# A change to a kernel

A Trainium2 kernel in raw Bass. Each change is traced through the code before it is run; then its result is given, and at the end why.

## The inputs

From the reference program:

~~~python
D_MODEL = 1024
BATCH = 1
SEQ = 256
DEPTH = 2
N_MIXERS = 2
N_SUBLAYERS = 3
ATTN_HEADS = 8
ATTN_HEAD_DIM = D_MODEL // (2 * ATTN_HEADS)
ATTN_V_DIM = 2 * ATTN_HEAD_DIM
Q_BLOCK = 128
NUM_BUCKETS = 32
MAX_DISTANCE = 128
HGRN_EXPAND = 128
HGRN_HEADS = D_MODEL // HGRN_EXPAND
HGRN_FORGET_DIM = HGRN_HEADS * HGRN_EXPAND
HGRN_HEAD_V = D_MODEL // HGRN_HEADS
HGRN_CHUNK = 64
D_FF = 2816
N_ATTN_LAYERS = (DEPTH + 1) // 2
N_HGRN_LAYERS = DEPTH // 2
EPS = 1e-6
N_ATTN_LAYERS_2 = (DEPTH + 1) // 2
N_CONV_LAYERS = DEPTH // 2
RMS_EPS = 1e-6
HEAD_DIM = 64
N_Q_HEADS = D_MODEL // HEAD_DIM
N_KV_HEADS = 4
GROUP = N_Q_HEADS // N_KV_HEADS
WINDOW = 128
ROT_DIM = HEAD_DIM // 4
ROPE_THETA = 500000.0
QKV_DIM = (N_Q_HEADS + 2 * N_KV_HEADS) * HEAD_DIM
NEG_INF = -1e30
CONV_WIDTH = 3
PEER_HEADS = 8
N_KEYS = 128
N_EXPERTS = N_KEYS * N_KEYS
PEER_TOPK = 16
QUERY_DIM = 256
QUERY_HALF = QUERY_DIM // 2
TOKEN_BLOCK = 128
_drawn_inputs = setup_inputs
def setup_inputs(seed=0):
    out = dict(first_inputs(seed))
    for name, value in second_inputs(seed + 1).items():
        if name != "x":
            out[name + "_2"] = value
    return out
def setup_inputs(seed=0):
    import zlib
    import numpy as np
    out = dict(_drawn_inputs(seed))
    spreads = {}
    factors = {'norm_g': 3.098,
     'attn_q_gain': 8.0,
     'attn_k_gain': 8.0,
     'attn_subln_gain': 5.699,
     'hgrn_out_gain': 8.0,
     'norm_ffn_2': 19.325,
     'attn_q_norm_2': 4.54,
     'attn_k_norm_2': 3.767,
     'attn_sinks_2': 34.984}
    for name, (base, spread) in spreads.items():
        noise = np.random.default_rng([zlib.crc32(name.encode()), seed]).standard_normal(out[name].shape)
        drawn = base * np.exp(spread * noise) if base else spread * noise
        out[name] = jnp.asarray(drawn.astype(out[name].dtype))
    for name, factor in factors.items():
        out[name] = (out[name] * factor).astype(out[name].dtype)
    return out
~~~

## The kernel

This version passes the check below. Parts that the changes do not touch are left out, as marked.

~~~python
import itertools
import math
from contextlib import ExitStack
import concourse.bass as bass
import numpy as np
from concourse import mybir
from concourse.alu_op_type import AluOpType as ALU
ACT = mybir.ActivationFunctionType
F32, F32R = mybir.dt.float32, mybir.dt.float32r
U32 = mybir.dt.uint32
BF16 = mybir.dt.bfloat16
F16 = mybir.dt.float16
AX = mybir.AxisListType
P = 128
T = 256
# ... lines 16 to 22 left out
CHUNK = 16
SLOTS = 4
NORMS = 10
HEADS = 8
EXP_J = 64
# ... lines 28 to 33 left out
COPIES = P // FEW
FEW_STEPS = HEADS * TOPK // COPIES
# ... lines 36 to 42 stand in the diff
MOD_PLAN = {("ffn_in", 0): (1, 0, 11), ("ffn_down", 0): (1, 0, 7), ("attn", 0): (2, 0, 3), ("ffn_in", 1): (1, 0, 11),
            ("ffn_down", 1): (1, 0, 7), ("ffn_in", 2): (1, 0, 11), ("ffn_down", 2): (1, 0, 7), ("ffn_in", 3): (1, 2, 4)}
RAW_PAIRS = 2
def raw_pairs(ph):
    return ph.pairs if ph.kind in ("swa", "query", "conv") else RAW_PAIRS
# ... lines 48 to 76 left out
class Phase:
    def __init__(self, kind, pair0, pairs, tiles, evac0, evacs, index, rp0=0):
        self.kind, self.pair0, self.pairs, self.tiles = kind, pair0, pairs, tiles
        self.evac0, self.evacs, self.index, self.rp0 = evac0, evacs, index, rp0
    def part(self, a, n):
        return Phase(self.kind, self.pair0 + a, n, self.tiles, self.evac0, self.evacs, self.index, a)
def stream_plan():
    ffn = lambda q: [("ffn_in", 11, CHUNK, 22, q), ("ffn_down", 8, KF // 2, 0, q)]
    rows = ffn(0) + [("attn", 6, CHUNK, 8, 0), ("out", 2, CHUNK, 0, 0)] + ffn(1) + ffn(2)
    rows += [("hgrn", 8, CHUNK, 12, 0), ("out", 2, CHUNK, 0, 1)] + ffn(3)
    rows += [("swa", 3, CHUNK, 6, 0), ("out", 2, CHUNK, 0, 2)]
    peer = lambda l: [("query", 4, CHUNK, 8, l)] + [(kind, HALF_CHUNKS // 2, CHUNK, 0, 2 * l + g)
                                                    for kind in ("expert_u", "expert_v") for g in range(P // EXP_J)]
    rows += peer(0) + [("conv", 6, CHUNK, 12, 0), ("out", 2, CHUNK, 0, 3)] + peer(1)
    plan, pair, evac = {}, 0, 1
    for kind, pairs, tiles, evacs, index in rows:
        plan[(kind, index)] = Phase(kind, pair, pairs, tiles, evac, evacs, index)
        pair += pairs
# ... lines 95 to 103 left out
def mods_by(plan, kind, index):
    return modulation_plan(plan)[(kind, index)][2] + 2 * MOD_PLAN[(kind, index)][2]
def pairs_of(eng, ph):
    first, end, rp0 = ph.pair0, ph.pair0 + ph.pairs, ph.rp0
    at = first
# ... lines 109 to 120 left out
def opened(eng, ph):
    first, n = MOD_PLAN.get((ph.kind, ph.index), (0, 0, ph.pairs))[1:]
    begin = 1 if (ph.kind, ph.index) == ("ffn_in", 0) else raw_pairs(ph)
    few = first + n
    cuts = [0, begin, few, ph.pairs] if ph.kind == "ffn_in" and few < ph.pairs else [0, begin, ph.pairs]
# ... lines 126 to 137 stand in the diff
    adds = lambda c: min(FEW_STEPS, max(c - DOTS - 2, 0))
    return range(FEW_STEPS + adds(m), FEW_STEPS + adds(m + 1))
def beyond_plan(ph, rp):
    first, n = MOD_PLAN[(ph.kind, ph.index)][1:]
    return not first <= rp < first + n if isinstance(rp, int) else ph.kind == "ffn_in" and first + n < ph.pairs
def each_pair(ph):
    for rp in range(ph.pairs):
        pair = ph.pair0 + rp
        yield ph.rp0 + rp, pair, pair % 2, pair // 2
def build(nc, x, cols, const, pick, lvmask, rel, bucket, c_row, ada, ffn_in, ffn_down, attn, out_w, hgrn, swa, conv,
# ... lines 148 to 150 left out
    phase_at = {ph.pair0: ph for ph in plan.values()}
# ... lines 152 to 156 left out
    with ExitStack() as ctx:
# ... lines 158 to 167 left out
        raw = at("raw", [P, SLOTS, CHUNK * P], F32, 0)
        w_lo = at("w_lo", [P, SLOTS, CHUNK * P], F32R, 0)
        w_hi = at("w_hi", [P, SLOTS, CHUNK * P], F32R, 32 * KB)
# ... lines 171 to 229 left out
        M = 184 * KB
# ... lines 231 to 263 left out
        route = at("route", [P, 3, T], F32, M + 20 * KB)
# ... lines 265 to 309 left out
        mz = psum("mz", [P, 4, 512])
# ... lines 311 to 318 left out
        hi_ready, lo_ready = sem("hi_ready"), sem("lo_ready")
# ... lines 320 to 351 left out
        best_d, best_e, rt_src, rt_mm, rt_cp = sem("best_d"), sem("best_e"), sem("rt_src"), sem("rt_mm"), sem("rt_cp")
# ... lines 353 to 362 left out
        few_in, lo_shared = sem("few_in"), sem("lo_shared")
# ... lines 364 to 384 left out
        def _(sp):
# ... lines 386 to 389 left out
            def first_weights(j):
                sp.dma_start(raw[:, j, 0:CHUNK * P], ffn_in[0][j]).then_inc(landed[j], 16)
# ... lines 392 to 401 left out
            sp.dma_start(raw[:, 2, 0:CHUNK * P], ffn_in[0][2]).then_inc(landed[2], 16)
            for s in range(MOD_STEPS - 2, MOD_STEPS):
                first_mods_in(s)
            sp.dma_start(raw[:, 3, 0:CHUNK * P], ffn_in[0][3]).then_inc(landed[3], 16)
# ... lines 406 to 408 left out
            def weights(ph, after=None):
                n = ph.tiles * P
                for rp, pair, half, lap in pairs_of(sp, ph):
                    for j in range(2):
# ... lines 413 to 415 left out
                        src = source[ph.kind][ph.index]
                        sp.dma_start(raw[:, 2 * half + j, 0:n], src[bass.ds(2 * rp + j, 1)]).then_inc(landed[2 * half + j], 16)
                    if after:
                        after(rp, half)
            def spill(l, rp):
# ... lines 421 to 427 stand in the diff
            def fetch(rp):
# ... lines 429 to 432 left out
            for ph in plan.values():
                l = ph.index // 2
                if ph.kind == "expert_u" and ph.index % 2:
                    for rp in range(ph.pairs):
# ... lines 437 to 439 left out
                elif ph.kind == "expert_v" and ph.index % 2 == 0:
                    for rp in range(2):
                        weights(ph.part(rp, 1))
                        spill(l, ph.pairs - 2 + rp)
# ... lines 444 to 450 left out
                elif ph.kind == "expert_v":
                    for rp in range(ph.pairs):
                        weights(ph.part(rp, 1))
                        if RING - 1 <= rp < ph.pairs - 1:
                            sp.wait_ge(ws_lo, HALF_CHUNKS * (2 * l + 1) + 2 * (rp + 1 - RING) + 2)
                            fetch(rp + 1)
                elif ph.pair0 == 0:
                    sp.wait_ge(bias_row, 1)
                    sp.dma_start(bias_dram, bias_sb[:]).then_inc(bias_out, 16)
                    weights(ph.part(2, ph.pairs - 2))
                elif ph.kind == "swa":
                    weights(ph.part(0, 1))
                    sp.dma_start(pick_sb[:], pick).then_inc(pick_in, 16)
                    weights(ph.part(1, ph.pairs - 1))
# ... lines 465 to 472 left out
        def _(pe):
# ... lines 474 to 494 left out
            def tile_product(outp, slot, tile0, rhs, k0, kn, last_k, wait_k=None):
                for k in range(kn):
# ... lines 497 to 499 left out
                    mm(outp, w_hi[:, slot, a:a + P], rhs[:, k0 + k].rearrange("p a t -> p (a t)"),
                       start=(k0 + k == 0), stop=False, skip_group_check=True)
                    last = mm(outp[:, 0:T], w_lo[:, slot, a:a + P], rhs[:, k0 + k, 0, :],
                              start=False, stop=(k0 + k == last_k), skip_group_check=True)
                return last
            def raw_part(n, outp, slot, tile0, k):
# ... lines 506 to 512 left out
            def raw_pair(ph, n):
                pair, half = ph.pair0, ph.pair0 % 2
                x0 = KD * (n - 1)
                def part(j, t, k):
                    return raw_part(n, pp[:, j, t], 2 * half + j, t * KD, k)
# ... lines 518 to 576 left out
                pe.wait_ge(lo_ready, 2 * pair + 2)
# ... lines 578 to 591 left out
            def first_pair(ph, n):
                pair, half = ph.pair0, ph.pair0 % 2
                def part(j, t, k):
                    return tile_product(pp[:, j, t], 2 * half + j, t * KD + k, hs, k, 1, KD - 1)
                pe.wait_ge(evac_done, ph.evac0)
                for j in range(2):
                    pe.wait_ge(lo_ready, 2 * pair + j + 1)
# ... lines 599 to 614 left out
            def products(ph, n):
# ... lines 616 to 620 left out
                raw = raw_pairs(ph) if n else 1
                for rp, pair, half, lap in each_pair(ph.part(1, raw - 1)):
                    for j in range(2):
                        pe.wait_ge(lo_ready, 2 * pair + j + 1)
# ... lines 625 to 628 left out
                for rp, pair, half, lap in pairs_of(pe, ph.part(raw, ph.pairs - raw)):
                    for j in range(2):
                        pe.wait_ge(lo_ready, 2 * pair + j + 1)
# ... lines 632 to 643 left out
            def ffn(q, n):
# ... lines 645 to 652 left out
                for rp, pair, half, lap in each_pair(ph):
                    if rp > 1:
                        pe.wait_ge(x_done, KD * n + rp - 1)
                    for j in range(2):
                        pe.wait_ge(lo_ready, 2 * pair + j + 1)
# ... lines 658 to 730 left out
            def diff_attention(n):
# ... lines 732 to 792 left out
                for rp, pair, half, lap in each_pair(ph):
                    for j in range(2):
# ... lines 795 to 797 left out
                        elif c > 1:
                            pe.wait_ge(lo_ready, 2 * pair + j + 1)
# ... lines 800 to 868 left out
            def recurrence(n):
# ... lines 870 to 916 left out
                for rp, pair, half, lap in each_pair(ph.part(1, ph.pairs - 1)):
                    for j in range(2):
                        c = 2 * rp + j
                        pe.wait_ge(lo_ready, 2 * pair + j + 1)
# ... lines 921 to 953 left out
            def swa_attention(n):
# ... lines 955 to 1027 left out
                for rp, pair, half, lap in each_pair(ph):
                    for j in range(2):
# ... lines 1030 to 1032 left out
                        elif c > 1:
                            pe.wait_ge(lo_ready, 2 * pair + j + 1)
# ... lines 1035 to 1066 left out
            def out_product(i, n, opening=halves_first):
                ph = plan[("out", i)]
                def part(j, k):
                    if k == 0:
                        pe.wait_ge(lo_ready, 2 * ph.pair0 + j + 1)
                        if i == 0:
                            pe.wait_ge(dv_in, 3 + j)
                        if i == 1:
                            pe.wait_ge(hg_v, 3 + j)
                        if i == 3:
                            pe.wait_ge(evac_done, plan[("conv", 0)].evac0 + plan[("conv", 0)].evacs + j - 1)
                    if j == 0:
                        pe.wait_ge(mix_lo, KD * i + k + 1)
                    for t in range(2):
                        last = tile_product(pp[:, j, t], 2 * (ph.pair0 % 2) + j, t * KD + k, us, k, 1, KD - 1)
                    if k == KD - 1:
                        last.then_inc(w_used, 1)
                opening(part)
                for rp, pair, half, lap in each_pair(ph.part(1, ph.pairs - 1)):
                    for j in range(2):
                        c = 2 * rp + j
                        pe.wait_ge(lo_ready, 2 * pair + j + 1)
# ... lines 1089 to 1092 left out
                        sums(n + 1, 2 * c - 4, 2 * c - 2)
            def up(ph, q, fresh=False):
# ... lines 1095 to 1102 stand in the diff
                            pe.wait_ge(gelu_done, HALF_CHUNKS * q + n - 3)
                        for t in range(2):
                            dst = pp[:, half, j, t * T:t * T + TD]
                            for k in range(KD):
                                a = (t * KD + k) * P
                                wh, wl = w_hi[:, 2 * half + j, a:a + P], w_lo[:, 2 * half + j, a:a + P]
                                mm(dst, wh, hs[:, k, 0, FEW:T], start=(k == 0), stop=False, skip_group_check=True)
                                mm(dst, wh, hs[:, k, 1, FEW:T], start=False, stop=False, skip_group_check=True)
                                last = mm(dst, wl, hs[:, k, 0, FEW:T], start=False, stop=(k == KD - 1), skip_group_check=True)
                        last.then_inc(w_used, 1)
            def turn_routes(l):
                pe.wait_ge(rt_src, l + 1)
                pe.wait_ge(few_cp, l + 1)
                for r in range(3):
                    for tb in range(TB):
                        src = gate_n[:, tb].rearrange("p h k -> p (h k)") if r == 2 else ij_f[:, r, tb]
                        last = nc.tensor.transpose(mz[:, r // 2, ((r % 2) * 2 + tb) * P:((r % 2) * 2 + tb + 1) * P], src, ident)
                last.then_inc(rt_mm, 1)
            def up_joined(ph, l, spread):
                for rp, pair, half, lap in each_pair(ph):
# ... lines 1123 to 1129 stand in the diff
                            pe.wait_ge(gelu_done, HALF_CHUNKS * (2 * l + 1) - 2 + 2 * j)
                        else:
                            pe.wait_ge(sum_done, HALF_CHUNKS * l + n - 1)
                        for t in range(2):
                            dst = pp[:, 1 - j, t]
                            for k in range(KD):
                                a = (t * KD + k) * P
                                mm(dst[:, 0:2 * TD], w_hi[:, 2 * half + j, a:a + P], hs[:, k, :, FEW:T], start=(k == 0), stop=False,
                                   skip_group_check=True)
# ... lines 1139 to 1146 stand in the diff
                pe.wait_ge(few_made, 2 * l + 1)
                pe.wait_ge(key_cp, TB * l + 2)
# ... lines 1149 to 1157 left out
            def peer(l, n):
# ... lines 1159 to 1162 left out
                for tb in range(TB):
                    for hp in range(16):
                        bank = (pp.rearrange("p a b n -> p (a b) n") if tb == 0 else mz)[:, hp // 4]
                        last = mm(bank[:, (hp % 4) * P:(hp % 4 + 1) * P], pj[:, hp, tb * P:(tb + 1) * P], key_t[:, hp],
# ... lines 1167 to 1169 left out
                pe.wait_ge(hs_ready, h_at(n) + KD)
                ph = plan[("expert_u", 2 * l)]
# ... lines 1172 to 1178 stand in the diff
                    pe.wait_ge(og_ready, g0 + n + 1)
                    if not isinstance(n, int) or g0 + n > 1:
# ... lines 1181 to 1190 left out
                def down_tile(half, j, e, k, start):
                    a = e * D + k * P
                    acc = bank_of(k)
                    mm(acc[:, 0:2 * TD], w_hi[:, 2 * half + j, a:a + P], w_split[:, j, e].rearrange("p a t -> p (a t)"),
                       start=start, stop=False, skip_group_check=True)
                    return mm(acc[:, 0:TD], w_lo[:, 2 * half + j, a:a + P], w_split[:, j, e, 0], start=False, stop=False,
                              skip_group_check=True)
                def down_waits(q, rp, pair, j):
                    pe.wait_ge(lo_ready, 2 * pair + j + 1)
# ... lines 1200 to 1208 left out
                def down_first(ph, q):
                    pair, half = ph.pair0, ph.pair0 % 2
                    down_waits(q, 0, pair, 0)
                    pe.wait_ge(g_used, g0 + STEPS)
                    pe.wait_ge(g_copied, g0 + STEPS)
# ... lines 1214 to 1226 left out
                def down_last(ph, q):
                    pair, half = ph.pair0, ph.pair0 % 2
# ... lines 1229 to 1241 left out
                assert plan[("expert_u", 2 * l + 1)].pair0 % 2 == 1
                down_first(ph, 2 * l)
                down(ph.part(1, ph.pairs - 1), 2 * l)
                ph = plan[("expert_v", 2 * l + 1)]
                down(ph.part(0, ph.pairs - 1), 2 * l + 1)
                few_fold(l)
                down_last(ph.part(ph.pairs - 1, 1), 2 * l + 1)
# ... lines 1249 to 1270 left out
        def _(act):
            link = step_counter(act, act_step)
            f = nc.scalar.activation
            def split(pair, half, lap, tiles):
                n = tiles * P
                for j in range(2):
                    split_one(pair, half, lap, n, j)
            def split_one(pair, half, lap, n, j):
                slot = 2 * half + j
                c = 2 * pair + j
                act.wait_ge(landed[slot], 16 * (lap + 1))
                if not isinstance(c, int) or c >= SLOTS:
                    act.wait_ge(w_used, c - SLOTS + 1)
                f(w_hi[:, slot, 0:n], raw[:, slot, 0:n], ACT.Copy).then_inc(hi_ready, 1)
# ... lines 1285 to 1292 left out
            def take_cross(ph, e, j, chunks_done):
                act.wait_ge(w_used, chunks_done)
                act.wait_ge(evac_done, e - 1)
                f(cross[:, j], pp[:, j, :, T:2 * T], ACT.Copy).then_inc(cross_ready, 1)
# ... lines 1297 to 1336 left out
            def norm(n, a, ph):
# ... lines 1338 to 1348 left out
                f(inv_w[:], mz[:, 0, T:2 * T], ACT.Copy).then_inc(inv_ready, 1)
# ... lines 1350 to 1365 left out
            def ffn(q, n):
# ... lines 1367 to 1377 left out
                if q == 0:
                    act.wait_ge(bias_flip, 1)
                    f(bias_t[:].rearrange("p h t -> p (h t)"), mz.rearrange("p a n -> p (a n)"), ACT.Copy).then_inc(bias_done, 1)
# ... lines 1381 to 1391 left out
            def diff_attention():
# ... lines 1393 to 1408 left out
                def keep_values(i, j, chunks_done):
                    act.wait_ge(w_used, chunks_done)
                    f(v_tok[:, :, 2 * i * P:2 * (i + 1) * P], pp[:, j, :, 0:T], ACT.Copy).then_inc(dv_in, 1)
# ... lines 1412 to 1418 left out
                def turned(h):
# ... lines 1420 to 1422 left out
                    f(probs_d[:, h % 4], mz[:, 2, 0:384], ACT.Copy).then_inc(pt_copied, 1)
# ... lines 1424 to 1434 left out
                def high(h):
                    act.wait_ge(mix_ready, h + 1)
                    f(us[:, h, 0, :], pj[:, 8 + h], ACT.Copy).then_inc(mix_hi, 1)
                load_modulation(ph, 0, 0)
                for rp, pair, half, lap in each_pair(ph):
                    for j in range(2):
                        c = 2 * rp + j
                        done = 2 * pair + j + 1
# ... lines 1443 to 1489 left out
            def recurrence():
# ... lines 1491 to 1498 left out
                def keep_values(i, j, chunks_done):
                    act.wait_ge(w_used, chunks_done)
                    f(val_tok[:, :, 2 * i * P:2 * (i + 1) * P], pp[:, j, :, 0:T], ACT.Copy).then_inc(hg_v, 1)
# ... lines 1502 to 1505 left out
                def keep_next(g):
                    act.wait_ge(level_mm[g], LEVELS + 1)
                    f(s_next[:, 2 * g:2 * g + 2].rearrange("p h t -> p (h t)"), mz[:, g, 0:T], ACT.Copy).then_inc(kept[g], 1)
# ... lines 1509 to 1514 left out
                def high(g):
                    act.wait_ge(mix_ready, KD + 2 * g + 2)
                    f(us[:, 2 * g:2 * g + 2, 0, :], pj[:, 8 + 2 * g:10 + 2 * g], ACT.Copy).then_inc(mix_hi, 2)
                act.dma_start(masks[:], lvmask).then_inc(masks_in, 16)
                for rp, pair, half, lap in each_pair(ph):
                    for j in range(2):
                        c = 2 * rp + j
                        done = 2 * pair + j + 1
# ... lines 1523 to 1567 left out
            def swa_attention():
# ... lines 1569 to 1587 left out
                def turned(h):
# ... lines 1589 to 1592 left out
                    f(probs_t[:, b].rearrange("p (c t) -> p c t", c=2), mz[:, 0:2, 0:384], ACT.Copy).then_inc(pt_copied, 1)
                def high(h):
                    act.wait_ge(o_ready, n0 + h + 1)
                    f(us[:, h, 0, :], mz[:, 2 + h % 2, 0:T], ACT.Copy).then_inc(mix_hi, 1)
                for rp, pair, half, lap in each_pair(ph):
                    for j in range(2):
# ... lines 1599 to 1608 left out
                        if c == 3:
# ... lines 1610 to 1612 left out
                            for i in range(2):
                                half_ = slice(64 * i, 64 * i + 64)
                                last = f(v_pad[:, :, :, i, half_].rearrange("p b t d -> p (b t) d"), src[:, :, half_], ACT.Copy)
# ... lines 1616 to 1629 left out
            def short_conv():
                ph = plan[("conv", 0)]
                def high(i):
                    act.wait_ge(mix_ready, KD * 2 + 2 * i + 2)
                    f(us[:, 2 * i:2 * i + 2, 0, :], ysum[:, 2 * i:2 * i + 2], ACT.Copy).then_inc(mix_hi, 2)
                for rp, pair, half, lap in each_pair(ph):
                    for j in range(2):
                        c = 2 * rp + j
                        closing = c == 2 * ph.pairs - 1
# ... lines 1639 to 1645 left out
                        if KD < c < 2 * ph.pairs - 1:
                            high(c - KD - 1)
                high(3)
            def peer(l, n):
# ... lines 1650 to 1653 left out
                for tb in range(TB):
                    act.wait_ge(key_mm, TB * l + tb + 1)
                    src = pp.rearrange("p a b n -> p (a b) n") if tb == 0 else mz
                    f(s_keys[:, tb].rearrange("p a k -> p (a k)"), src.rearrange("p a n -> p (a n)"), ACT.Copy).then_inc(key_cp, 1)
# ... lines 1658 to 1660 left out
                def up_kept(ph):
                    for rp, pair, half, lap in pairs_of(act, ph):
                        for j in range(2):
                            split_next(ph, rp, pair, half, lap, j)
                            gelu(gate_a[:, bass.ds(4 * rp + 2 * j, 2), :], pair, half, j)
                c0 = 2 * plan[("expert_v", 2 * l)].pair0
                def high(m):
# ... lines 1668 to 1674 left out
                    f(w_split[:, m % 2, :, 0], src, ACT.Copy).then_inc(ws_hi, 1)
# ... lines 1676 to 1678 left out
                def gate_copy(n):
                    u, s_ = n // 4, n % 4
                    act.wait_ge(g_used, STEPS * l + n + 1)
# ... lines 1682 to 1686 left out
                    f(gate_out[:, u % 2, :, s_ * STEP_T:(s_ + 1) * STEP_T], src[:, EXP_J:P], ACT.Copy,
                      scale=1.0 / GATE_SCALE).then_inc(g_copied, 1)
                ph = plan[("expert_u", 2 * l)]
                up_kept(ph.part(0, 9))
                act.wait_ge(few_mm, l + 1)
                f(x_rows[:], mz[:, 0:2].rearrange("p a n -> p (a n)"), ACT.Copy).then_inc(few_cp, 1)
# ... lines 1693 to 1710 stand in the diff
                        if n > LEAD:
                            gate_copy(n - LEAD - 1)
                        if n == LEAD:
                            act.wait_ge(rt_src, l + 1)
                            act.wait_ge(few_in, 16 * COPIES * (2 * l + 1))
                            gates = gate_n[0:FEW, 0].rearrange("p h k -> p (h k)")
# ... lines 1717 to 1719 left out
                        if n == HALF_CHUNKS - 1:
                            act.wait_ge(gate_spilled[1], unit_count(l + 1, 1))
                            act.wait_ge(g_used, STEPS * (l + 1))
# ... lines 1723 to 1726 left out
                        f(act_out[:, j], pp[:, 1 - j, :, TD:2 * TD], ACT.Copy).then_inc(cross_in, 1)
# ... lines 1728 to 1746 left out
            split_one(0, 0, 0, CHUNK * P, 0)
            act.wait_ge(norm_sum, 1)
            f(inv_rms[:], mz[:, 0, 0:TB], ACT.Sqrt, bias=eps, scale=1.0 / D).then_inc(norm_rms, 1)
            split_one(0, 0, 0, CHUNK * P, 1)
            act.wait_ge(x_hat, 2)
            for k in range(KD):
# ... lines 1753 to 1755 left out
                f(hs[:, k, 0, :], h32[:, k], ACT.Copy).then_inc(norm_hi, 1)
# ... lines 1757 to 1778 left out
        def _(dve):
# ... lines 1780 to 1782 left out
            def split_one(pair, half, n, j):
                slot = 2 * half + j
                dve.wait_ge(hi_ready, 2 * pair + j + 1)
                v.tensor_tensor(w_lo[:, slot, 0:n], raw[:, slot, 0:n], w_hi[:, slot, 0:n].bitcast(F32), ALU.subtract)\
                 .then_inc(lo_ready, 1)
# ... lines 1788 to 1798 stand in the diff
                    if pair + 1 == PAIRS:
# ... lines 1800 to 1806 left out
            def raw_low(n, k):
                dve.wait_ge(xs_hi, KD * (n - 1) + k + 1)
                x_ = xs_of(n, k)
                v.scalar_tensor_tensor(x_[:, 0:T], xT[:, k], a_mul[:, n, k:k + 1], x_[:, T + 2:2 * T + 2].bitcast(F32),
                                       ALU.mult, ALU.subtract).then_inc(xs_ready, 1)
            def shift_columns(n):
                rows = ((xs[:, 0:5], a_add[:, n, 0:5]), (xs_1[:], a_add[:, n, 5:KD])) if n == 1 else ((xs[:], a_add[:, n]),)
                for x_, add in rows:
                    link(v.tensor_copy(x_[:, :, T], add))
                    link(v.tensor_copy(x_[:, :, 2 * T + 2], add))
                    for at_ in (T, 2 * T + 2):
                        link(v.tensor_tensor(x_[:, :, at_ + 1], add, x_[:, :, at_].bitcast(F32), ALU.subtract))
            def take_raw(ph, n, c, dst):
                j = c % 2
                dve.wait_ge(inv_ready, n)
                dve.wait_ge(w_used, 2 * ph.pair0 + c + 1)
# ... lines 1823 to 1850 left out
            def modulation(ph, rp, j):
                if (ph.kind, ph.index) in mod_plan and not beyond_plan(ph, rp):
                    per, col, steps = mod_plan[(ph.kind, ph.index)]
                    rp = rp - MOD_PLAN[(ph.kind, ph.index)][1]
                    mod_columns(per, col, steps, 2 * rp + j, j, rp)
            def norm(n, a, ph):
                for k in range(a, KD):
                    raw_low(n, k)
                split_next(ph, 0, ph.pair0, ph.pair0 % 2, 0)
                dve.wait_ge(norm_rms, n + 1)
                v.reciprocal(inv_rms[:], inv_rms[:]).then_inc(norm_inv, 1)
            def norm_behind(n, c):
# ... lines 1863 to 1866 left out
                for k in range(a, b + 1):
                    if k < b:
                        v.scalar_tensor_tensor(h32[:, k], xT[:, k], a_mul[:, n, k:k + 1], inv_w[:], ALU.mult, ALU.mult).then_inc(norm_h, 1)
                    if k > a:
                        dve.wait_ge(norm_hi, h_at(n) + k)
                        v.scalar_tensor_tensor(hs[:, k - 1, 1, :], h32[:, k - 1], a_add[:, n, k - 1:k],
                                               hs[:, k - 1, 0, :].bitcast(F32), ALU.add, ALU.subtract).then_inc(hs_ready, 1)
            def add_to_x(ps, g, xk, done):
                v.scalar_tensor_tensor(xk, ps[0], g, xk, ALU.mult, ALU.add).then_inc(x_half, 1)
                dve.wait_ge(x_half, done + 1)
                v.scalar_tensor_tensor(xk, ps[1], g, xk, ALU.mult, ALU.add).then_inc(x_done, 1)
            def ffn(q, n):
                ph = plan[("ffn_in", q)]
                for rp, pair, half, lap in opened(dve, ph):
                    opening = isinstance(rp, int) and rp == 0
                    for j in range(2):
                        e, m = ph.evac0 + 2 * rp + j, KF * q + 2 * rp + j
                        raw = n and isinstance(rp, int) and rp < RAW_PAIRS
# ... lines 1885 to 1937 left out
            def out_product(i, n):
                ph = plan[("out", i)]
                if i == 0:
                    dve.wait_ge(lo_ready, 2 * ph.pair0 + 2)
# ... lines 1942 to 1956 left out
            def diff_attention():
# ... lines 1958 to 2009 left out
                def low(h):
                    dve.wait_ge(mix_hi, h + 1)
                    v.tensor_tensor(us[:, h, 1, :], pj[:, 8 + h], us[:, h, 0, :].bitcast(F32), ALU.subtract).then_inc(mix_lo, 1)
# ... lines 2013 to 2069 left out
            def recurrence():
# ... lines 2071 to 2120 left out
                def low(g):
                    dve.wait_ge(mix_hi, KD + 2 * g + 2)
                    v.tensor_tensor(us[:, 2 * g:2 * g + 2, 1, :], pj[:, 8 + 2 * g:10 + 2 * g],
                                    us[:, 2 * g:2 * g + 2, 0, :].bitcast(F32), ALU.subtract).then_inc(mix_lo, 2)
# ... lines 2125 to 2164 left out
            def swa_attention():
# ... lines 2166 to 2204 left out
                def low(h):
                    dve.wait_ge(mix_hi, 2 * KD + h + 1)
                    v.tensor_tensor(us[:, h, 1, :], mz[:, 2 + h % 2, 0:T], us[:, h, 0, :].bitcast(F32), ALU.subtract).then_inc(mix_lo, 1)
# ... lines 2208 to 2248 left out
            def short_conv():
# ... lines 2250 to 2265 left out
                def low(i):
                    k = 2 * i
                    dve.wait_ge(mix_hi, KD * 3 + k + 2)
                    v.tensor_tensor(us[:, k:k + 2, 1, :], ysum[:, k:k + 2], us[:, k:k + 2, 0, :].bitcast(F32), ALU.subtract)\
                     .then_inc(mix_lo, 2)
                v.memset(zpad[:, :, 0:2], 0.0)
                for rp, pair, half, lap in each_pair(ph):
                    for j in range(2):
                        c = 2 * rp + j
                        closing = c == 2 * ph.pairs - 1
# ... lines 2276 to 2289 left out
            def peer(l, n):
                norm(n, KD - 2, plan[("query", l)])
                projections(plan[("query", l)], n)
                def candidates(tb, h0):
                    tv = top_v[:, tb, 2 * h0:2 * h0 + 8].rearrange("p (h s) k -> p h s k", s=2)
                    a_ = tv[:, :, 0].unsqueeze(3).to_broadcast([P, 4, TOPK, TOPK])
                    b_ = tv[:, :, 1].unsqueeze(2).to_broadcast([P, 4, TOPK, TOPK])
# ... lines 2297 to 2303 stand in the diff
                    link(v.tensor_copy(sel_b[:, :, tb], sel_u[:, :, tb]))
                    tf = top_b[:, tb].rearrange("p (h s) k -> p h s k", s=2)
                    for s in range(2):
                        e = eq.rearrange("p h (k m) -> p h k m", m=TOPK)
# ... lines 2308 to 2315 stand in the diff
                few_h = lambda e: hs[:, :, e, 0:FEW].bitcast(F32).unsqueeze(2).to_broadcast([P, KD, COPIES, FEW])
                v.tensor_tensor(h_few[:], few_h(0), few_h(1), ALU.add).then_inc(few_made, 1)
                v.tensor_copy(iota_b[:], iota[:, 0:TOPK])
# ... lines 2319 to 2334 stand in the diff
                    v.scalar_tensor_tensor(fetched[b][:], fetched[b][:], 1.0, x_rows[:], ALU.mult, ALU.mult,
                                           accum_out=few_act[:, i:i + 1]).then_inc(row_used, 1)
                def few_add(i):
# ... lines 2338 to 2343 left out
                    else:
                        dve.wait_ge(row_used, FEW_STEPS * (2 * l + 1) + i)
# ... lines 2346 to 2358 stand in the diff
                    dve.wait_ge(rt_cp, l + 1)
                    v.tensor_copy(route_b[:, 0:2], route[:, 0:2])
                    link(v.tensor_scalar(route_b[:, 2], route[:, 2], GATE_SCALE, None, ALU.mult))
                    link(v.scalar_tensor_tensor(rest[:], route[:, 2], GATE_SCALE, route_b[:, 2], ALU.mult, ALU.subtract))
                    link(v.tensor_copy(route_b[:, 3], rest[:]))
# ... lines 2364 to 2379 left out
                    v.scalar_tensor_tensor(ga, spread_[:, 0:EXP_J], 1.0 / GATE_SCALE, ga, ALU.mult, ALU.mult).then_inc(g_used, 1)
# ... lines 2381 to 2395 stand in the diff
                            dve.wait_ge(gelu_done, HALF_CHUNKS * (2 * l + 1))
                        if 0 <= n - LEAD - 1 < STEPS:
                            times(n - LEAD - 1, (n - LEAD - 1) % 2)
                        if 0 <= n - LEAD + 1 < STEPS:
                            build(n - LEAD + 1, (n - LEAD + 1) % 2)
                        if rp + 1 not in POOL_HALVES:
# ... lines 2402 to 2411 left out
                def low(m):
# ... lines 2413 to 2419 left out
                    v.tensor_tensor(w_split[:, m % 2, :, 1], src, w_split[:, m % 2, :, 0].bitcast(F32), ALU.subtract).then_inc(ws_lo, 1)
                dve.wait_ge(g_used, STEPS * (l + 1))
# ... lines 2422 to 2444 left out
                for b in range(4):
                    if b < 3:
                        dve.wait_ge(y_mm, 3 * l + b + 1)
                    else:
                        dve.wait_ge(w_used, 2 * (ph.pair0 + ph.pairs))
# ... lines 2450 to 2518 left out
            split_one(0, 0, CHUNK * P, 0)
            first_columns(2)
            split_one(0, 0, CHUNK * P, 1)
# ... lines 2522 to 2553 left out
        def _(pool):
            g_ = nc.gpsimd
            def ffn(q):
                ph = plan[("ffn_in", q)]
                for rp, pair, half, lap in pairs_of(pool, ph):
                    for j in range(2):
                        m = KF * q + 2 * rp + j
                        pool.wait_ge(u_ready, m + 1)
                        tile = us[:, bass.ds(2 * rp + j, 1)]
                        g_.tensor_copy(tile[:, :, 0], u32[:, j:j + 1]).then_inc(u_hi, 1)
# ... lines 2564 to 2573 stand in the diff
                    last.then_inc(done, by)
                def fetch(i):
# ... lines 2576 to 2578 left out
                    b = row_slot(l, i)[0]
                    g_.indirect_dma_start(out=fetched[b][:], out_offset=None, in_=src,
# ... lines 2581 to 2590 stand in the diff
                    fetch(i)
# ... lines 2592 to 2598 stand in the diff
                ph = plan[("hgrn", 0)]
                def multiply_spans(g):
# ... lines 2601 to 2631 left out
            def split_attention(ph):
                pool.wait_ge(lo_ready, 2 * ph.pair0 + 2)
                for rp, pair, half, lap in each_pair(ph):
                    for j in range(2):
                        slot = 2 * (1 - half) + j
                        pool.wait_ge(hi_ready, 2 * pair + j + 3)
                        g_.tensor_tensor(w_lo[:, slot], raw[:, slot], w_hi[:, slot].bitcast(F32), ALU.subtract)\
                          .then_inc(lo_ready, 1)
            link = step_counter(pool, pool_step)
            for k in range(KD):
                pool.wait_ge(norm_hi, k + 1)
                g_.tensor_tensor(hs[:, k, 1, :], h32[:, k], hs[:, k, 0, :].bitcast(F32), ALU.subtract).then_inc(hs_ready, 1)
# ... lines 2644 to 2696 left out
def kernel(**inputs):
# ... lines 2698 to 2702 left out
    def tiles(w, order=None):
# ... lines 2704 to 2730 left out
    up = a["peer_u_2"].reshape(2, P, P, KD, P).transpose(0, 2, 4, 3, 1)
    up = up.reshape(2 * P // EXP_J, EXP_J // 2, 2, P, KD * P).transpose(0, 1, 3, 2, 4)
# ... lines 2733 to 2757 left out
~~~

## The check

Each version is built for the chip and then run in the instruction-level simulator with its race detector on. The run must end, and the outputs must be finite and agree with the reference within bounds. A version can fail by a data race, a semaphore race, a deadlock, NaN or inf, wrong values, a read of memory that it has not written, or a refusal by the build. The simulator fills memory that was never written with NaN and refuses most reads of bytes that still belong to an earlier tile.

## Change 1, to the kernel above

~~~diff
--- before.py
+++ after.py
@@ -36,7 +36,7 @@
 ROW_RING = 3
 UNITS = TD // UNIT_T
 STEPS = TD // STEP_T
-LEAD = 3
+LEAD = 1
 HALF_CHUNKS = EXP_J // 2
 RING = 4
 MOD_STEPS = 8
@@ -126,12 +126,12 @@
     for a, b in zip(cuts, cuts[1:]):
         yield from pairs_of(eng, ph.part(a, b - a))
 PIECES = 2
-DVE_HALVES = (5, 7, 9, 12, 14, 15)
+DVE_SPLITS = ((5, 1), (6, 0), (6, 1), (7, 0), (12, 0), (12, 1), (13, 0), (13, 1))
 POOL_HALVES = (2, 6, 10, 14)
 DOTS = 26
-def shared_count(l, second, rp):
-    before = (len(DVE_HALVES) + len(POOL_HALVES)) * l + len(DVE_HALVES) * second
-    return before + (POOL_HALVES if second else DVE_HALVES).index(rp) + 1
+def shared_count(l, at):
+    order = DVE_SPLITS + tuple((rp, 2) for rp in POOL_HALVES)
+    return len(order) * l + order.index(at) + 1
 def row_steps(m):
     if m < DOTS:
         return range(m * FEW_STEPS // DOTS, (m + 1) * FEW_STEPS // DOTS)
@@ -421,7 +421,7 @@
                 for j in range(2):
                     sp.wait_ge(gelu_done, HALF_CHUNKS * (2 * l + 1) + 2 * rp + j + 1)
                     sp.dma_start(act_dram[2 * rp + j], act_out[:, j]).then_inc(act_spilled[j], 16)
-                if rp % 2 and rp >= LEAD:
+                if rp % 2 == 0 and rp > LEAD:
                     u = (rp - LEAD) // 2
                     sp.wait_ge(g_copied, STEPS * l + 4 * u + 4)
                     sp.dma_start(gate_dram[u], gate_out[:, u % 2]).then_inc(gate_spilled[u % 2], 16)
@@ -1095,8 +1095,8 @@
                 for rp, pair, half, lap in each_pair(ph):
                     for j in range(2):
                         n = 2 * rp + j
-                        if j and rp in DVE_HALVES:
-                            pe.wait_ge(lo_shared, shared_count(q // 2, 0, rp))
+                        if (rp, j) in DVE_SPLITS:
+                            pe.wait_ge(lo_shared, shared_count(q // 2, (rp, j)))
                         else:
                             pe.wait_ge(lo_ready, 2 * pair + j + 1)
                         if not fresh:
@@ -1123,7 +1123,7 @@
                     for j in range(2):
                         n = 2 * rp + j
                         if j and rp in POOL_HALVES:
-                            pe.wait_ge(lo_shared, shared_count(l, 1, rp))
+                            pe.wait_ge(lo_shared, shared_count(l, (rp, 2)))
                         else:
                             pe.wait_ge(lo_ready, 2 * pair + j + 1)
                         if rp == 0:
@@ -1139,8 +1139,6 @@
                                 last = mm(dst[:, 0:TD], w_lo[:, 2 * half + j, a:a + P], hs[:, k, 0, FEW:T], start=False,
                                           stop=(k == KD - 1), skip_group_check=True)
                         last.then_inc(w_used, 1)
-                        if n == 0:
-                            turn_routes(l)
                         if 0 <= n - LEAD < STEPS:
                             spread(n - LEAD, 1 - j)
             def few_rows(l):
@@ -1172,7 +1170,9 @@
                 up(ph.part(0, 2), 2 * l, fresh=True)
                 up(ph.part(2, 6), 2 * l)
                 few_rows(l)
-                up(ph.part(8, ph.pairs - 8), 2 * l)
+                up(ph.part(8, ph.pairs - 9), 2 * l)
+                turn_routes(l)
+                up(ph.part(ph.pairs - 1, 1), 2 * l)
                 g0 = STEPS * l
                 def spread(n, b):
                     pe.wait_ge(oi_ready, g0 + n + 1)
@@ -1693,18 +1693,17 @@
                 act.wait_ge(few_made, 2 * l + 2)
                 for c in range(COPIES):
                     act.dma_start(few_idx[c * FEW:(c + 1) * FEW], id_u[:, c * FEW_STEPS:(c + 1) * FEW_STEPS]).then_inc(few_in, 16)
-                up_kept(ph.part(9, ph.pairs - 10))
+                up_kept(ph.part(9, ph.pairs - 11))
                 act.wait_ge(best_d, l + 1)
                 f(gate_e[:], gate_e[:], ACT.Exp).then_inc(best_e, 1)
+                up_kept(ph.part(ph.pairs - 2, 1))
+                act.wait_ge(rt_mm, l + 1)
+                f(route[:].rearrange("p a t -> p (a t)"), mz.rearrange("p a n -> p (a n)")[:, 0:3 * T], ACT.Copy).then_inc(rt_cp, 1)
                 up_kept(ph.part(ph.pairs - 1, 1))
                 ph = plan[("expert_u", 2 * l + 1)]
                 for rp, pair, half, lap in each_pair(ph):
                     for j in range(2):
                         n = 2 * rp + j
-                        if n == 1:
-                            act.wait_ge(rt_mm, l + 1)
-                            f(route[:].rearrange("p a t -> p (a t)"), mz.rearrange("p a n -> p (a n)")[:, 0:3 * T], ACT.Copy)\
-                             .then_inc(rt_cp, 1)
                         if n:
                             gelu_joined(n - 1)
                         split_next(ph, rp, pair, half, lap, j)
@@ -1788,11 +1787,13 @@
             def split_even(pair, half):
                 dve.wait_ge(hi_ready, 2 * pair + 1)
                 v.tensor_tensor(w_lo[:, 2 * half], raw[:, 2 * half], w_hi[:, 2 * half].bitcast(F32), ALU.subtract).then_inc(lo_ready, 2)
-            def split_odd(l, rp):
+            def split_here(l, i):
+                rp, j = DVE_SPLITS[i]
                 pair = plan[("expert_u", 2 * l)].pair0 + rp
-                slot = 2 * (pair % 2) + 1
-                dve.wait_ge(hi_ready, 2 * pair + 2)
-                v.tensor_tensor(w_lo[:, slot], raw[:, slot], w_hi[:, slot].bitcast(F32), ALU.subtract).then_inc(lo_shared, 1)
+                slot = 2 * (pair % 2) + j
+                dve.wait_ge(hi_ready, 2 * pair + j + 1)
+                v.scalar_tensor_tensor(w_lo[:, slot], raw[:, slot], 1.0, w_hi[:, slot].bitcast(F32), ALU.mult, ALU.subtract)\
+                 .then_inc(lo_shared, 1)
             def split_next(ph, rp, pair, half, j):
                 tiles = ph.tiles
                 if isinstance(pair, int):
@@ -2297,7 +2298,8 @@
                     link(v.tensor_tensor(cand.rearrange("p h (a b) -> p h a b", b=TOPK), a_, b_, ALU.add))
                     for h in range(4):
                         top16(best_v[:, tb, h0 + h], best_i[:, tb, h0 + h], cand[:, h])
-                def look_up(tb):
+                def look_up(l, tb):
+                    split_here(l, 4 * tb)
                     v.tensor_copy(top_b[:, tb], top_i[:, tb])
                     v.tensor_scalar(sel_u[:, 0, tb], best_i[:, tb], 4, None, ALU.logical_shift_right)
                     link(v.tensor_scalar(sel_u[:, 1, tb], best_i[:, tb], 15, None, ALU.bitwise_and))
@@ -2308,8 +2310,11 @@
                         wide = [P, HEADS, TOPK, TOPK]
                         link(v.tensor_tensor(e, sel_b[:, s, tb].unsqueeze(3).to_broadcast(wide),
                                              iota_b[:].unsqueeze(1).unsqueeze(1).to_broadcast(wide), ALU.is_equal))
+                        split_here(l, 4 * tb + 1 + 2 * s)
                         link(v.tensor_tensor(e, e, tf[:, :, s].unsqueeze(2).to_broadcast(wide), ALU.mult))
                         link(v.tensor_reduce(ij_f[:, s, tb].rearrange("p (h k) -> p h k", k=TOPK), e, AX.X, ALU.add))
+                        if s == 0:
+                            split_here(l, 4 * tb + 2)
                 dve.wait_ge(key_mm, TB * l + TB)
                 dve.wait_ge(key_cp, TB * l + TB)
                 dve.wait_ge(hs_ready, h_at(n) + KD)
@@ -2319,16 +2324,12 @@
                 for tb in range(TB):
                     for hp in range(16):
                         top16(top_v[:, tb, hp], top_i[:, tb, hp], s_keys[:, tb, hp])
-                        if tb and hp == 10:
-                            split_odd(l, DVE_HALVES[2])
                     for h0 in (0, 4):
                         candidates(tb, h0)
-                    split_odd(l, DVE_HALVES[3 * tb])
-                    look_up(tb)
+                    look_up(l, tb)
                     if tb == 0:
                         link(v.scalar_tensor_tensor(id_f[:], ij_f[0:FEW, 0, 0], float(P), ij_f[0:FEW, 1, 0], ALU.mult, ALU.add))
                         v.tensor_scalar(id_u[:], id_f[:], float(P * P - 1), float(P * P * l), ALU.min, ALU.add).then_inc(few_made, 1)
-                        split_odd(l, DVE_HALVES[1])
                 def few_dot(i):
                     b, landed_ = row_slot(l, i)
                     dve.wait_ge(row_in[b], landed_)
@@ -2346,13 +2347,11 @@
                         v.scalar_tensor_tensor(y_rows[:], src[:], few_w[:, i:i + 1], y_rows[:], ALU.mult, ALU.add).then_inc(row_used, 1)
                 v.tensor_tensor(gate_e[:], best_v[:], best_v[:, :, :, 0:1].to_broadcast([P, TB, HEADS, TOPK]), ALU.subtract)\
                  .then_inc(best_d, 1)
-                split_odd(l, DVE_HALVES[4])
                 dve.wait_ge(best_e, l + 1)
                 link(v.tensor_reduce(gsum[:, 0], gate_e[:], AX.X, ALU.add))
                 link(v.reciprocal(gsum[:, 1], gsum[:, 0]))
                 v.tensor_tensor(gate_n[:], gate_e[:], gsum[:, 1].unsqueeze(3).to_broadcast([P, TB, HEADS, TOPK]), ALU.mult)\
                  .then_inc(rt_src, 1)
-                split_odd(l, DVE_HALVES[5])
                 g0 = STEPS * l
                 def take_routes():
                     dve.wait_ge(few_cp, l + 1)
@@ -2381,15 +2380,14 @@
                 if l == 0:
                     link(v.tensor_copy(iota_rep[:], iota.unsqueeze(1).unsqueeze(3).to_broadcast([P, STEP_G, P, 2])))
                 ph = plan[("expert_u", 2 * l + 1)]
-                dve.wait_ge(lo_ready, 2 * ph.pair0 + 2)
                 def join(n):
                     dve.wait_ge(cross_in, HALF_CHUNKS * l + n + 1)
                     v.tensor_tensor(act_out[:, n % 2], act_out[:, n % 2], pp[:, 1 - n % 2, :, 0:TD], ALU.add).then_inc(sum_done, 1)
+                take_routes()
+                dve.wait_ge(lo_ready, 2 * ph.pair0 + 2)
                 for rp, pair, half, lap in each_pair(ph):
                     for j in range(2):
                         n = 2 * rp + j
-                        if n == 1:
-                            take_routes()
                         if n:
                             join(n - 1)
                         if n == LEAD + 1:
@@ -2564,10 +2562,10 @@
                         pool.wait_ge(u_hi, m + 1)
                         g_.tensor_tensor(tile[:, :, 1], u32[:, j:j + 1], tile[:, :, 0].bitcast(F32), ALU.subtract).then_inc(u_lo, 1)
             def experts(l):
-                def split(pair, half, j, done, by=1):
+                def split(pair, half, j, done, by=1, pieces=1):
                     slot = 2 * half + j
                     pool.wait_ge(hi_ready, 2 * pair + j + 1)
-                    n = CHUNK * P // PIECES
+                    n = CHUNK * P // pieces
                     for a in range(0, CHUNK * P, n):
                         last = g_.tensor_tensor(w_lo[:, slot, a:a + n], raw[:, slot, a:a + n], w_hi[:, slot, a:a + n].bitcast(F32),
                                                 ALU.subtract)
@@ -2581,10 +2579,14 @@
                                           in_offset=bass.IndirectOffsetOnAxis(ap=few_idx[:, k:k + 1], axis=0)).then_inc(row_in[b], 16)
                 ph = plan[("expert_u", 2 * l)]
                 pool.wait_ge(lo_ready, 2 * ph.pair0 + 2)
+                by = 1
                 for rp, pair, half, lap in each_pair(ph):
                     for j in range(2):
-                        if not (j and rp + 1 in DVE_HALVES):
-                            split(pair + 1, 1 - half, j, lo_ready, 2 if rp + 1 in DVE_HALVES else 1)
+                        if (rp + 1, j) in DVE_SPLITS:
+                            by += 1
+                        else:
+                            split(pair + 1, 1 - half, j, lo_ready, by)
+                            by = 1
                 pool.wait_ge(few_in, 16 * COPIES * (2 * l + 1))
                 pool.wait_ge(rt_src, l + 1)
                 for i in range(ROW_RING):
@@ -2592,7 +2594,7 @@
                 ph = plan[("expert_u", 2 * l + 1)]
                 for rp, pair, half, lap in each_pair(ph):
                     if rp in POOL_HALVES:
-                        split(pair, half, 1, lo_shared)
+                        split(pair, half, 1, lo_shared, pieces=PIECES)
                 for i in range(ROW_RING, 2 * FEW_STEPS):
                     fetch(i)
             def recurrence():
~~~

### Trace

1. Hunks in order.
- `LEAD` 3 to 1.
- `DVE_HALVES` becomes `DVE_SPLITS`, eight (rp, j) entries. `shared_count` becomes 12 per layer.
- SP `spill`: the unit condition moves to even rp above LEAD (`g_copied`, `gate_out`, `gate_spilled`).
- PE `up` and `up_joined`: new `lo_shared` counts. `turn_routes` (mz, `rt_mm`) moves from n == 0 of the joined half to before the last pair of the first half.
- ACT: the `route` copy (`rt_cp`) moves with it, between pairs 14 and 15.
- DVE: `split_here` replaces `split_odd`, with eight calls inside `look_up`. `take_routes` moves before the joined loop.
- Pool: `split` takes `pieces`, and the skipped increments accumulate in `by`.

2. Split counts. Does each chunk of the first half get one w_lo and the right count? Pool visits (rp+1, j). (5,0) adds 1; (5,1), (6,0), (6,1) and (7,0) are skipped, so `by` reaches 5 and (7,1) adds 5. (12,0) to (13,1) are skipped, and (14,0) adds 5. At (7,1) PE waits 2*pair+2 and at (14,0) 2*pair+1; both totals match. The skipped chunks wait on `lo_shared` 1..4 and 5..8 (plus 12l). `look_up(l, tb)` issues indices 4tb, +1, +2, +3, so the order equals `DVE_SPLITS`. Closed.

3. Can Pool's `lo_shared` increments mix with those of DVE? Pool's rp 2 of the second half comes after its wait `rt_src, l + 1`, which DVE raises after split index 7. Its count is 12l+9, as `shared_count(l, (2, 2))` gives. Closed.

4. Is `scalar_tensor_tensor(w_lo, raw, 1.0, w_hi, mult, subtract)` legal? It has two SBUF tensors starting at partition 0, an immediate scalar, and raw*1 - w_hi. The write lies over raw at the same address, element for element, as before. The Trainium skill (VectorE page) allows two SBUF inputs in the same quadrant. Closed.

5. Does a split inside `look_up` block a cycle? Index 3, (7,0), needs `hi_ready` from ACT's iteration 6, which lies inside `up_kept(ph.part(0, 9))` and before the `few_made` wait. Index 7, (13,1), needs ACT's iteration 12, inside `up_kept(ph.part(9, 5))` covering 9..13. That iteration's `gelu` of (12,0) needs PE at `lo_shared` 5, already issued by DVE. Closed.

6. Route turning. PE runs pairs 8..14, then waits `rt_src` and `few_cp`. `rt_src` needs `best_e`, which ACT gives after pair 13. ACT does pair 14, then waits `rt_mm`, which PE gives after pair 14. mz banks 0 and 1 were copied to `x_rows` before `few_cp`. No cycle. `take_routes` waits `rt_cp` before reading `route`, and `build(0)`, now at n = 0, follows it in DVE's program order. The SBUF neighbours of `route` are left out.

7. SP spill. Old: rp = 3, 5, ..., 15 gave u = 0..6. New: rp = 2, 4, ..., 14 gives u = (rp-1)//2 = 0..6. Unit u needs `g_copied` 4u+4, from `gate_copy(4u+3)`, at ACT n = 4u+3+2 = 4u+5. The same spill's gelu wait for chunk 2rp+1 = 4u+5 is met by `gelu_joined` at n = 4u+6. Seven units, 28 steps. Closed.

8. What is STEPS, whose defining constants are left out? In the passing code DVE runs `times(n - 4)` only for n up to HALF_CHUNKS-1 = 31, so it reaches step 27. ACT at n == 31 waits `g_used, STEPS * (l + 1)` before it copies the crosses of chunk 31 and increments `cross_in`, so any step after DVE's `join(31)` would be too late. Hence STEPS is at most 28. ACT in that code also ran `gate_copy(27)` at n = 31, waiting `g_used` 28l+28 when STEPS is 28. With a smaller STEPS that wait could not be met. STEPS is 28, and it matches the seven spilled units.

9. PE and DVE under LEAD = 1. `if 0 <= n - LEAD < STEPS: spread(n - LEAD, 1 - j)`: n = 1 gives spread 0 in bank 0, the same bank as before since 3 and 1 have the same parity. n = 28 gives spread 27, and n = 29 is excluded. DVE: n = 0 builds 0; n = 1 builds 1; n = 2 waits `gelu_done` for the 32 chunks of the first half and runs `times(0)`; n = 29 runs `times(27)`. `0 <= n - LEAD - 1 < STEPS` excludes n = 30 and 31. `g_used` for layer 0 ends at 28.

10. ACT under LEAD = 1. Is its consumer bounded the same way? The lines are `if n > LEAD: gate_copy(n - LEAD - 1)`, with no upper bound. First trip: n = 2, `gate_copy(0)`, waits `g_used` 1. Middle: n = 16, `gate_copy(14)`, waits 15. n = 29: `gate_copy(27)`, waits 28, met. n = 30: `gate_copy(28)`, whose printed line is `act.wait_ge(g_used, STEPS * l + n + 1)`, so it waits 29. n = 31 would wait 30. With LEAD = 3 the last argument was exactly 27, which is why no bound was needed.

11. Can anything raise `g_used` to 29 in layer 0? The printed increment sits in `times`, limited to 28 steps. The next come from layer 1's `times`. DVE at n = 31 runs `join(30)`, waiting `cross_in` 31, which ACT raises only at the end of its n = 30 trip, after the blocked wait. DVE therefore cannot leave layer 0. PE also stalls, as it waits `sum_done` for later chunks and DVE cannot give it. The cycle is ACT on `g_used` 29, DVE on `cross_in` 31. The wait precedes whatever the left-out body of `gate_copy` does.

12. Remaining place: at n == LEAD ACT sends the gates after `few_in` has reached its full earlier count, so the index transfers are not confused with the new ones. Their destination lines are left out.

13. Weighing: splits, routes, banks and spills close. The unbounded `gate_copy` blocks in layer 0 on every schedule. An unseen overlap around the earlier `route` write is only possible. The forecast is a hang.

Verdict before the run: it deadlocks (chance of passing: 4 in 100).

### Result

The version deadlocked.

~~~text
DeadlockException: Deadlock detected!
simulate(): machine quiescent with 7 timeline(s) still parked — deadlock:
  Core 0: DVE waits for ACT, ACT waits for DVE.
  The program has branches, so an instruction said to be still to come may never run.
  Core 0: DVE is stuck at I-26533 (TensorTensor, kernel.py:2385): cross_in (Sem236) is 30 and must be >= 31. ACT I-21325 (Activation, kernel.py:1726) would add 1, but comes 3 instructions after I-21321, where ACT is stuck; 33 more instructions would add to it.
  Core 0: ACT is stuck at I-21321 (EventSemaphore, just before kernel.py:1687): g_used (Sem229) is 28 and must be >= 29. DVE I-27951 (TensorScalarPtr, kernel.py:2379) would add 1, but comes 795 instructions after I-26533, where DVE is stuck; 27 more instructions would add to it.
  Core 0: PL is stuck at I-29473 (RegisterMove, just before kernel.py:2578): row_used (Sem251) is 0 and must be >= 1. DVE I-26546 (TensorScalarPtr, kernel.py:2336) would add 1, but comes 7 instructions after I-26533, where DVE is stuck; 127 more instructions would add to it.
  Core 0: PE is stuck at I-12409 (EventSemaphore, just before kernel.py:1194): ws_lo (Sem240) is 0 and must be >= 1. DVE I-26538 (TensorTensor, kernel.py:2418) would add 1, but comes 3 instructions after I-26533, where DVE is stuck; 127 more instructions would add to it.
  Core 0: SP is stuck at I-1209 (DMACopy, kernel.py:423): gelu_done (Sem238) is 62 and must be >= 63. ACT I-21327 (Activation, kernel.py:1678) would add 1, but comes 4 instructions after I-21321, where ACT is stuck; 57 more instructions would add to it.
~~~

## Trying a fix

Steps 10 and 11 found it. The message's ACT wait, g_used 28 and must be >= 29, is gate_copy(28) at n = 30, let through by `if n > LEAD:`; the DVE wait, cross_in 30 and must be >= 31, is join(30) at n = 31. The copies need the bound STEPS that times has.

~~~diff
--- before.py
+++ after.py
@@ -1708,5 +1708,5 @@
                             gelu_joined(n - 1)
                         split_next(ph, rp, pair, half, lap, j)
-                        if n > LEAD:
+                        if 0 <= n - LEAD - 1 < STEPS:
                             gate_copy(n - LEAD - 1)
                         if n == LEAD:
~~~

ACT now copies steps 0 to 27, so its last wait is g_used 28, which times(27) meets, and g_copied ends at 28 per layer as down_first expects. The trips n = 30 and 31 go on to raise cross_in. The earlier write of route, whose neighbours in SBUF are left out, and the moved turn_routes could still hide a race or an overlap that the deadlock kept from showing; this is the main risk. Chance of passing: 66 in 100.

The patched version passed the check.

The pass confirms that, with steps 28 and 29 no longer asked for, ACT, DVE and PE finish, and that the moved `turn_routes` and `take_routes` hid no second fault that the check finds; the patched version was not run on a chip. The patch cures the fault. It gives up neither an overlap nor a part of the change. PE's `spread` and DVE's `build` and `times` already have bounds, so no other printed place needs mending.

## Why change 1 failed

The rule comes from the code and the message: a wait needs an increment that can precede it. In the passing kernel the missing upper bound was harmless, because with `LEAD = 3` the last trip asked for step 31 - 4 = 27, which is the last step. A chip would hang too, as the Trainium skill's page on hangs names unsatisfiable semaphore waits as a cause.

The trace in hindsight. The forecast was right. Step 10 decided it, and step 11 closed the cycle; step 8 had derived STEPS = 28 although its defining constants are left out, and the run agrees.

Step 11 is false in part: "PE also stalls, as it waits `sum_done` for later chunks". Chunk 31 needs `sum_done` 30, and joins 0 to 29 supply exactly 30, so PE finishes the joined half. The message has it waiting for `ws_lo` 1 afterwards.

Steps 6 and 12 leave the neighbours of `route` and the gates' destination open. The pass of the patched version shows that the checker finds nothing there, and settles nothing about a chip.

To carry over. When a constant that offsets one loop's pipeline stages is changed, run the last trips of every engine's use of it and check that each reaches the last step and none goes beyond it, whether a bound or the end of the loop sees to that; a guard such as `n > LEAD` may have been safe only because the old offset ended exactly at the last step.
